# A change to a kernel

A Trainium2 kernel in raw Bass. Each change is traced through the code before it is run; then its result is given, and at the end why.

## The inputs

From the reference program:

~~~python
D_MODEL = 1024
BATCH = 1
SEQ = 128
DEPTH = 1
DEC_BATCH = 1
DEC_SEQ = 256
PAST_LEN = 128
GRID_W = 64
N_HEADS = 8
HEAD_DIM = 64
V_DIM = 2 * HEAD_DIM
AXIS_DIM = HEAD_DIM // 2
ROPE_THETA = 10000.0
N_FOURIER_GROUPS = 4
FOURIER_GROUP = D_MODEL // N_FOURIER_GROUPS
D_FF = 2816
N_EXPERTS = 8
TOP_K = 2
Q_BLOCK = 128
EPS = 1e-6
SUBLN_EPS = 1e-5
N_MOD = 6
LAMBDA_INIT_0 = 0.8 - 0.6 * math.exp(-0.3 * 0)
kernel_name = "hybrid_diffattn_fnet_prefix_diffusion_step"
F32 = jnp.float32
_drawn_inputs = setup_inputs
def setup_inputs(seed: int = 0) -> dict:
    key = jax.random.key(seed)
    ks = iter(jax.random.split(key, 40))
    nrm = lambda shape, s: jax.random.normal(next(ks), shape, F32) * s
    gain = lambda n: 1.0 + 0.02 * jax.random.normal(next(ks), (n,), F32)
    d = D_MODEL
    inv_d = d ** -0.5
    return {
        "x_prompt": nrm((BATCH, SEQ, d), 1.0),
        "x_sample": nrm((DEC_BATCH, DEC_SEQ, d), 1.0),
        "c": nrm((DEC_BATCH, d), 1.0),
        "cache_k_0": nrm((DEC_BATCH, PAST_LEN, N_HEADS, 2 * HEAD_DIM), 1.0),
        "cache_v_0": nrm((DEC_BATCH, PAST_LEN, N_HEADS, V_DIM), 1.0),
        "c_ctx": nrm((d,), 1.0),
        "ada_w_0": nrm((d, N_MOD * d), 0.5 * inv_d),
        "ada_b_0": nrm((N_MOD * d,), 0.02),
        "norm1_g_0": gain(d),
        "norm2_g_0": gain(d),
        "w_qkv_0": nrm((d, 3 * N_HEADS * 2 * HEAD_DIM), inv_d),
        "lambda_q1_0": nrm((HEAD_DIM,), 0.1),
        "lambda_k1_0": nrm((HEAD_DIM,), 0.1),
        "lambda_q2_0": nrm((HEAD_DIM,), 0.1),
        "lambda_k2_0": nrm((HEAD_DIM,), 0.1),
        "subln_g_0": gain(V_DIM),
        "w_o_0": nrm((N_HEADS * V_DIM, d), inv_d),
        "w_gu_0": nrm((d, 2 * D_FF), inv_d),
        "w_down_0": nrm((D_FF, d), D_FF ** -0.5),
        "ada_w_1": nrm((d, N_MOD * d), 0.5 * inv_d),
        "ada_b_1": nrm((N_MOD * d,), 0.02),
        "norm1_g_1": gain(d),
        "norm2_g_1": gain(d),
        "w_fourier_1": nrm((d, d), inv_d),
        "w_router_1": nrm((d, N_EXPERTS), inv_d),
        "w_gu_e_1": nrm((N_EXPERTS, d, 2 * D_FF), inv_d),
        "w_down_e_1": nrm((N_EXPERTS, D_FF, d), D_FF ** -0.5),
        "final_norm_g": gain(d),
    }
def setup_inputs(seed=0):
    import zlib
    import numpy as np
    out = dict(_drawn_inputs(seed))
    spreads = {}
    factors = {'norm1_g_0': 3.117,
     'norm2_g_0': 5.082,
     'lambda_k1_0': 3.571,
     'lambda_q2_0': 3.299,
     'lambda_k2_0': 4.447,
     'subln_g_0': 8.0,
     'norm1_g_1': 52.994,
     'norm2_g_1': 8.987,
     'final_norm_g': 9.599,
     'cache_k_0': 8.0,
     'cache_v_0': 8.0}
    for name, (base, spread) in spreads.items():
        noise = np.random.default_rng([zlib.crc32(name.encode()), seed]).standard_normal(out[name].shape)
        drawn = base * np.exp(spread * noise) if base else spread * noise
        out[name] = __import__('jax').numpy.asarray(drawn.astype(out[name].dtype))
    for name, factor in factors.items():
        out[name] = (out[name] * factor).astype(out[name].dtype)
    return out
~~~

## The kernel

This version passes the check below. Parts that the changes do not touch are left out, as marked.

~~~python
from contextlib import ExitStack
import numpy as np
import concourse.bass as bass
from concourse import mybir
F32 = mybir.dt.float32
F32R = mybir.dt.float32r
I32 = mybir.dt.int32
U32 = mybir.dt.uint32
ALU = mybir.AluOpType
ACT = mybir.ActivationFunctionType
AX = mybir.AxisListType
P = 128
D = 1024
# ... lines 14 to 19 stand in the diff
D_FF = 2816
N_EXP = 8
FFC = D_FF // 256
# ... lines 23 to 25 left out
SCALE = HD ** -0.5
HALF = 512
UNIT = 2048
RAW = 6
RING = 3
def ffn_units():
    out = []
    for c in range(FFC):
        out += [("gu", c, 0), ("gu", c, 1)]
        if c:
            out.append(("down", c - 1, 0))
# ... lines 37 to 61 stand in the diff
SPLIT_AT = [u for u, it in enumerate(STREAM) if it[0] != "ada"]
ADA_AT = [u for u, it in enumerate(STREAM) if it[0] == "ada"]
QKV0, WO0 = 0, len(QKV_UNITS)
FFN0 = WO0 + 4
WF0 = FFN0 + NU
# ... lines 67 to 70 left out
PER_PAIR = 2 * NU
# ... lines 72 to 78 left out
def build(nc, t):
    with ExitStack() as ctx:
        def sb(name, shape, dt=F32, stack=ctx):
            return stack.enter_context(nc.sbuf_tensor(name, shape, dt))
        def sem(name):
            return ctx.enter_context(nc.semaphore(name))
        ps = ctx.enter_context(nc.psum_tensor("ps", [P, 8, HALF], F32))
        raw = sb("raw", [P, RAW, UNIT])
# ... lines 87 to 93 stand in the diff
        tri = sb("tri", [P, P])
        ones = sb("ones", [P, 1])
# ... lines 96 to 100 left out
        modv = sb("modv", [P, 6, 2, KC, 2])
        mod_a = sb("mod_a", [P, 4, KC, 2])
# ... lines 103 to 153 left out
            return (sb("qT", [P, 2, TOK], F32, s), sb("kT", [P, 2, HALF], F32, s),
                    sb("prob", [P, 2, 2, TOK], F32, s), sb("amap", [P, 2, TOK], F32, s),
                    sb("aT", [P, 2, TOK], F32, s))
        h_hi, h_lo = over(phase_h)
        qT, kT, prob, amap, aT = over(phase_attn)
        def dense(s):
            sb("skip_h", [P, 2, KC, TOK], F32, s)
            h32 = sb("h32", [P, KC, TOK], F32, s)
# ... lines 162 to 171 left out
            with ExitStack() as q:
                ff_hi = sb("ff_hi", [P, 2, 2, TOK], F32R, q)
                ff_lo = sb("ff_lo", [P, 2, 2, TOK], F32R, q)
                tnh = sb("tnh", [P, 2, TOK], F32, q)
                hb = sb("hb", [P, 2, TOK], F32, q)
# ... lines 177 to 181 left out
        def one_or_other(s):
            with ExitStack() as q:
                xe = sb("xe", [P, 2, 2, KC, P], F32R, q)
            with ExitStack() as q:
                more = (sb("x_tok", [P, KC, P], F32, q), sb("x_hT", [P, 2, P], F32, q), sb("x_y", [P, D], F32, q))
# ... lines 187 to 199 left out
        qbuf = xn
        obuf = xn
        yacc = xn
        f_cos = xn
        final_g = mrow[:, 0:2, :].rearrange("p a n -> p (a n)")
        raw_loaded = [sem(f"raw_loaded{i}") for i in range(RAW)]
        hi_ready, lo_ready, unit_used, ada_used = map(sem, ("hi_ready", "lo_ready", "unit_used", "ada_used"))
# ... lines 207 to 219 stand in the diff
        o_sq, o_sum, o_ms, o_rs, on_ready = map(sem, ("o_sq", "o_sum", "o_ms", "o_rs", "on_ready"))
        gbc_ps, gbc_sb, proj_acc = map(sem, ("gbc_ps", "gbc_sb", "proj_acc"))
        tanh_ready, ffh_ready, ffhi_ready, fflo_ready, y_ps, y_added = map(
            sem, ("tanh_ready", "ffh_ready", "ffhi_ready", "fflo_ready", "y_ps", "y_added"))
        dft1_ps, dft1_act, dft1_dve, dft2_ps, ft_hi, ft_lo = map(
            sem, ("dft1_ps", "dft1_act", "dft1_dve", "dft2_ps", "ft_hi", "ft_lo"))
        logit_ps, logit_sb, r_neg, r_exp, mask_ready, pos_ps, pos_sb, gate_ready = map(
            sem, ("logit_ps", "logit_sb", "r_neg", "r_exp", "mask_ready", "pos_ps", "pos_sb", "gate_ready"))
        tokT_ps, tok_hi_ready, tok_lo_ready, zeroed = map(sem, ("tokT_ps", "tok_hi_ready", "tok_lo_ready", "zeroed"))
        cols_ready, sel_ready, selT_ps, selT_sb, rows_ps, rows_sb, xe_ps, xe_hi_ready, xe_lo_ready = map(
            sem, ("cols_ready", "sel_ready", "selT_ps", "selT_sb", "rows_ps", "rows_sb", "xe_ps", "xe_hi_ready",
# ... lines 231 to 262 left out
        def nth(i, j, c):
            return 2 * FFC * i + FFC * j + c
# ... lines 265 to 270 stand in the diff
                dst = slot_view(slot, kind)
                if kind == "ada":
# ... lines 273 to 284 left out
            for u, (kind, a, b) in enumerate(STREAM):
                if u >= RAW:
                    before = u - RAW
# ... lines 288 to 334 left out
        def wait_moe_loaded(eng, i, m):
            s = (MOE_U0 + m) % RAW
            more = moe_slot_total[s] * (m // PER_PAIR)
            eng.wait_ge(raw_loaded[s], moe_loaded[m % PER_PAIR] + more + moe_slot_total[s] * i)
        @block.gpsimd
        def _(pool):
            def load_bias(g):
# ... lines 342 to 348 stand in the diff
            load_bias(0)
            for r, name in enumerate(("lambda_q1_0", "lambda_k1_0", "lambda_q2_0", "lambda_k2_0")):
                pool.dma_start(lamv[:, r, :], t[name].partition_broadcast(P)).then_inc(lam_loaded, 16)
# ... lines 352 to 391 left out
            def norm_pool(n):
                for k in range(TILES):
                    pool.wait_ge(ssq_ready, 3 * n + k + 1)
                    pool.tensor_scalar(msq[:, n, k:k + 1], ssq[:, n, k:k + 1], 1.0 / D, EPS,
                                       ALU.mult, ALU.add).then_inc(msq_ready, 1)
                    pool.wait_ge(msq_ready, 3 * n + k + 1)
                    pool.tensor_tensor(rstd[:, n, k:k + 1], msq[:, n, k:k + 1], mhalf[:, 0:1],
                                       ALU.pow).then_inc(rstd_ready, 1)
# ... lines 400 to 410 stand in the diff
            pool.dma_start(iota[:], t["iota"]).then_inc(route_loaded, 16)
# ... lines 412 to 422 stand in the diff
                                   ALU.mult, ALU.add).then_inc(o_ms, 1)
                pool.wait_ge(o_ms, k + 1)
# ... lines 425 to 442 stand in the diff
            act.dma_start(ident[:], t["ident"]).then_inc(ident_loaded, 16)
            row = 0
            for name, n in (("c_ctx", 8), ("c", 8), ("norm1_g_0", 8), ("norm2_g_0", 8),
                            ("norm1_g_1", 8), ("norm2_g_1", 8), ("subln_g_0", 1)):
                src = t[name] if name != "c" else t[name].rearrange("b n -> (b n)")
                act.dma_start(vecs[row:row + n, :], src.rearrange("(k p) -> k p", p=P)).then_inc(vecs_loaded, 16)
# ... lines 449 to 451 left out
            def split_hi(s):
                u = SPLIT_AT[s]
                wait_loaded(act, u)
                if s >= RING:
                    act.wait_ge(unit_used, s - RING + 1)
                act.activation(ring_hi[:, s % RING, :], raw[:, u % RAW, :], ACT.Copy).then_inc(hi_ready, 1)
            def x_ready(n, k):
                if n == 0:
                    act.wait_ge(x_loaded, 32)
                else:
                    act.wait_ge(x_upd, 6 * n - 3 + k + 1)
            def norm_act(n, turned, split, gate_no):
                for k in range(TILES):
                    x_ready(n, k)
                    act.activation(xn[:, k, :], x[:, k, :], ACT.Square,
                                   accum_out=ssq[:, n, k:k + 1]).then_inc(ssq_ready, 1)
# ... lines 468 to 480 stand in the diff
                act.wait_ge(x_upd, 6 * q) if q else act.wait_ge(o_sb, 24)
                for j in range(4):
                    act.wait_ge(gbc_ps, 4 * q + j + 1)
# ... lines 484 to 486 left out
            act.activation(cond_t[:].rearrange("p c k -> p (c k)"), vecsT[:, 0:16], ACT.Tanh,
                           scale=0.5).then_inc(cond_tanh, 1)
# ... lines 489 to 495 stand in the diff
                if s + 2 < len(QKV_UNITS):
                    split_hi(QKV0 + s + 2)
# ... lines 498 to 512 left out
            def exps(i):
                n = P if i % 3 == 0 else TOK
                act.wait_ge(negmax, i + 1)
                if i >= 2:
                    act.wait_ge(a_ready, i - 1)
                for m in range(2):
                    ins = act.activation(prob[:, i % 2, m, 0:n], ps[:, 2 * (i % 2) + m, 0:n], ACT.Exp,
                                         bias=nmx[:, i % 2, m:m + 1], scale=SCALE,
                                         accum_out=sums[:, i % 2, m:m + 1])
                ins.then_inc(exp_done, 1)
            def map_turned(i):
                n = P if i % 3 == 0 else TOK
                act.wait_ge(aT_ps, i + 1)
                if i >= 2:
                    act.wait_ge(o_ps, i - 1)
# ... lines 528 to 556 stand in the diff
                    if c:
                        act.wait_ge(ffh_ready, 2 * c)
                    for j in range(2):
                        act.activation(tnh[:, j, :], ps[:, 2 * j, 0:TOK], ACT.Tanh, scale=0.5).then_inc(tanh_ready, 1)
                    if c >= 2:
                        act.wait_ge(unit_used, FFN0 + FFN_UNITS.index(("down", c - 2, 0)) + 1)
# ... lines 563 to 568 stand in the diff
                act.wait_ge(dft1_ps, n + 1)
# ... lines 570 to 577 stand in the diff
            for s in range(2):
                split_hi(WF0 + s + 2)
# ... lines 580 to 613 left out
            with act.Fori(0, PAIRS) as i:
# ... lines 615 to 620 left out
                for m in range(PER_PAIR + 1):
                    if m:
                        j, (kind, c, kh) = (m - 1) // NU, FFN_UNITS[(m - 1) % NU]
                        if kind == "gu" and kh == 1:
                            act.wait_ge(unit_used, MOE0 + m + PER_PAIR * i)
                            act.activation(et[:, par(j, c), :], ps[:, par(j, c), 0:256], ACT.Tanh,
                                           scale=0.5).then_inc(et_ready, 1)
# ... lines 628 to 679 left out
        def _(dve):
# ... lines 681 to 685 left out
            def split_lo(s):
                u = SPLIT_AT[s]
                dve.wait_ge(hi_ready, s + 1)
                dve.tensor_tensor(ring_lo[:, s % RING, :], raw[:, u % RAW, :],
                                  ring_hi[:, s % RING, :].bitcast(F32), ALU.subtract).then_inc(lo_ready, 1)
# ... lines 691 to 702 left out
            for r in range(2):
                dve.tensor_tensor_reduce(junk[:], lamv[:, 2 * r, :], lamv[:, 2 * r + 1, :], 1.0, 0.0,
                                         ALU.mult, ALU.add, lams[:, r:r + 1]).then_inc(lam_sum, 1)
                dve.wait_ge(lam_sum, r + 1)
            dve.wait_ge(lam_exp, 1)
            link(dve.tensor_scalar(lam[:], lams[:, 2:3], lams[:, 3:4], LAMBDA_INIT, ALU.subtract, ALU.add))
# ... lines 709 to 715 stand in the diff
                for c in range(2):
                    ins = dve.tensor_copy(
                        modv[:, g, :, :, c].rearrange("p v (h q) -> p (v h) q", h=2).rearrange("p j q -> p q j"),
                        src[:, :, :, c])
# ... lines 720 to 726 stand in the diff
                    dve.tensor_tensor(h_lo[:, :, k * P:(k + 1) * P], h32[:, :, k * P:(k + 1) * P],
                                      h_hi[:, :, k * P:(k + 1) * P].bitcast(F32), ALU.subtract).then_inc(hlo_ready, 1)
                return low
            def norm_dve(n, turned, split):
                gs, vs, gc, vc, row = NORMS[n]
                dve.wait_ge(modv_ready, max(gs, gc) + 1)
# ... lines 733 to 735 left out
                ins.then_inc(mod_a_ready, 1)
                dve.wait_ge(mod_a_ready, n + 1)
# ... lines 738 to 746 stand in the diff
                    if k:
                        low(k - 1)
                low(TILES - 1)
            norm_dve(0, 0, 0)
            def rope(n):
                buf = (qbuf, kbuf)[n // 2]
                for k in (1, 2):
# ... lines 754 to 761 left out
                    for f in range(2):
                        for a in range(2):
                            ins = dve.tensor_tensor(halves(g8(rope_b[:]))[:, :, a, f, :], halves(g8(xs))[:, :, a, 1 - f, :],
                                                    halves(table(sin))[:, :, a, f, :], ALU.mult)
# ... lines 766 to 789 stand in the diff
                link(dve.tensor_reduce(mx[:, i % 2, :], ps[:, 2 * (i % 2):2 * (i % 2) + 2, 0:n], AX.X, ALU.max))
                dve.tensor_scalar(nmx[:, i % 2, :], mx[:, i % 2, :], -SCALE, None, ALU.mult).then_inc(negmax, 1)
            def difference(i):
                n = P if i % 3 == 0 else TOK
                dve.wait_ge(exp_done, i + 1)
                link(dve.reciprocal(rs[:, i % 2, :], sums[:, i % 2, :]))
                link(dve.tensor_scalar(l1[:, i % 2:i % 2 + 1], rs[:, i % 2, 1:2], lam[:, 0:1], None, ALU.mult))
                link(dve.tensor_scalar(prob[:, i % 2, 1, 0:n], prob[:, i % 2, 1, 0:n], l1[:, i % 2:i % 2 + 1], None, ALU.mult))
                if i >= 2:
                    dve.wait_ge(aT_ps, i - 1)
                dve.scalar_tensor_tensor(amap[:, i % 2, 0:n], prob[:, i % 2, 0, 0:n], rs[:, i % 2, 0:1],
                                         prob[:, i % 2, 1, 0:n], ALU.mult, ALU.subtract).then_inc(a_ready, 1)
# ... lines 802 to 820 stand in the diff
                                  ALU.add).then_inc(o_sum, 1)
            for k in range(TILES):
                dve.wait_ge(o_rs, k + 1)
                dve.tensor_tensor(obuf[:, k, :].rearrange("p (h d) -> p h d", d=P),
                                  obuf[:, k, :].rearrange("p (h d) -> p h d", d=P),
                                  o_rstd[:, k, :].unsqueeze(2).to_broadcast([P, HEADS, P]),
                                  ALU.mult).then_inc(on_ready, 1)
            low = low_parts(1)
            for k in range(TILES):
                dve.wait_ge(xT_ps, 3 + k + 1)
                dve.wait_ge(o_sum, TILES)
                for q in range(2):
                    ins = dve.tensor_scalar(h32[:, 4 * q:4 * q + 4, k * P:(k + 1) * P],
# ... lines 834 to 841 stand in the diff
                for k in range(TILES):
                    if k < 2:
# ... lines 844 to 848 left out
                    cols = slice(n * HALF, (n + 1) * HALF)
                    link(dve.tensor_tensor(xn[:, k, cols], ps[:, n * 3 + k, :], gbc[:, COND[k], cols], ALU.mult))
                    dve.tensor_tensor(x[:, k, cols], x[:, k, cols], xn[:, k, cols], ALU.add).then_inc(x_upd, 1)
# ... lines 852 to 861 stand in the diff
                    dve.wait_ge(y_ps, 5 * c + n + 1)
                else:
                    dve.wait_ge(unit_used, FFN0 + FFN_UNITS.index(("down", c, 0)) + 1)
                dst = yacc[:, k, half * HALF:(half + 1) * HALF]
                if c == 0:
                    dve.tensor_copy(dst, ps[:, 4 + n % 3, :]).then_inc(y_added, 1)
# ... lines 868 to 882 stand in the diff
                        if c:
                            dve.wait_ge(fflo_ready, 2 * (c - 1) + j + 1)
                        link(dve.scalar_tensor_tensor(hb[:, j, :], tnh[:, j, :], 1.0, ps[:, 2 * j, 0:TOK],
# ... lines 886 to 904 stand in the diff
                for n in range(2):
                    for k in range(TILES):
                        cols = slice(n * HALF, (n + 1) * HALF)
                        link(dve.tensor_tensor(buf[:, k, cols], buf[:, k, cols], gbc[:, COND[k], cols], ALU.mult))
                        dve.tensor_tensor(x[:, k, cols], x[:, k, cols], buf[:, k, cols], ALU.add).then_inc(x_upd, 1)
# ... lines 910 to 977 left out
            for n in range(2 * TILES):
                dve.wait_ge(tok_hi_ready, n + 1)
                cols = slice((n % 2) * HALF, (n % 2 + 1) * HALF)
# ... lines 981 to 985 left out
            def combine(e, k):
                for half in range(2):
                    n = 2 * k + half
                    cols = slice(half * HALF, (half + 1) * HALF)
# ... lines 990 to 1037 left out
            with dve.If(blocks > 0):
                with dve.Fori(0, EXTRA) as b:
# ... lines 1040 to 1055 left out
                    for n in range(6):
                        k, half = n // 2, n % 2
                        cols = slice(half * HALF, (half + 1) * HALF)
# ... lines 1059 to 1071 left out
        def _(pe):
# ... lines 1073 to 1076 left out
            def ada_unit(g, k):
                n = KC * g + k
                u = ADA_AT[n]
                wait_loaded(pe, u)
                if k == 0 and g:
                    pe.wait_ge(modv_ready, g)
                for j in range(4):
                    ins = pe.matmul(ps[32 * j:32 * j + 32, 7, :], cond[:, k, :],
                                    raw[:, u % RAW, j * HALF:(j + 1) * HALF], start=(k == 0), stop=(k == KC - 1))
                ins.then_inc(ada_used, 1)
# ... lines 1087 to 1093 stand in the diff
            pe.transpose(ps[:, 6, 0:49], vecs[:], ident[0:49, 0:49]).then_inc(vecsT_ps, 1)
            pe.wait_ge(cond_ready, 1)
# ... lines 1096 to 1109 stand in the diff
                    for q in range(KC):
                        ins = pe.transpose(ps[:, 2 * k + q // 4, (q % 4) * P:(q % 4 + 1) * P],
                                           xn[:, k, q * P:(q + 1) * P], ident[:])
                    ins.then_inc(xT_ps, 1)
# ... lines 1114 to 1126 stand in the diff
                pe.wait_ge(lo_ready, first + s + 1)
                slot = (first + s) % RING
                for k in range(TILES):
                    if hsem is not None:
                        pe.wait_ge(hsem, hbase + k + 1)
                    for q in range(4):
                        kc = kh * 4 + q
                        cols = slice(k * P, (k + 1) * P)
# ... lines 1135 to 1139 left out
                ins.then_inc(unit_used, 1)
            for s, (_, n, kh) in enumerate(QKV_UNITS):
# ... lines 1142 to 1161 stand in the diff
                h, k = i // 3, i % 3
                pe.wait_ge(qT_sb, h + 1)
                pe.wait_ge(kT_sb, h + 1)
                if i >= 2:
                    pe.wait_ge(exp_done, i - 1)
                keys = slice(0, P) if k == 0 else slice(P, HALF)
                for m in range(2):
                    rows = slice(HD * m, HD * m + HD)
                    ins = pe.matmul(ps[:, 2 * (i % 2) + m, 0:(P if k == 0 else TOK)],
                                    qT[rows, h % 2, k * P:(k + 1) * P], kT[rows, h % 2, keys], start=True, stop=True)
                ins.then_inc(score_ps, 1)
            def turn_map(i):
                pe.wait_ge(a_ready, i + 1)
                if i:
                    pe.wait_ge(aT_sb, i)
                for b in range(1 if i % 3 == 0 else 3):
                    ins = pe.transpose(ps[:, 4, b * P:(b + 1) * P], amap[:, i % 2, b * P:(b + 1) * P], ident[:])
                ins.then_inc(aT_ps, 1)
            def values(i):
                h, k = i // 3, i % 3
                cols = slice(h * P, (h + 1) * P)
                pe.wait_ge(aT_sb, i + 1)
                if i:
# ... lines 1185 to 1202 stand in the diff
            def projection(first, w, hsem, hbase):
                for s in range(4):
                    n, kh = s // 2, s % 2
                    project(first, n, kh, s, 3 * n, proj_acc, 4 * w + 2 * n, hsem if s == 0 else None, hbase)
            pe.wait_ge(h32_ready, 6)
# ... lines 1208 to 1210 left out
            pe.wait_ge(hlo_ready, 9)
            for s, (kind, c, kh) in enumerate(FFN_UNITS):
                pe.wait_ge(lo_ready, FFN0 + s + 1)
                slot = (FFN0 + s) % RING
                if kind == "gu":
                    if kh == 0 and c:
                        pe.wait_ge(ffh_ready, 2 * c)
                    for q in range(4):
                        for b in range(4):
                            w = q * HALF + (b % 2) * 256 + (b // 2) * P
                            cols = slice(w, w + P)
# ... lines 1222 to 1224 left out
                else:
# ... lines 1226 to 1228 left out
                    for n in range(6):
# ... lines 1230 to 1232 left out
                        for j in range(2):
                            cols = slice(k * P, (k + 1) * P)
                            w = slice(j * D + half * HALF, j * D + (half + 1) * HALF)
                            ins = mm3(ps[:, 4 + n % 3, :], ff_hi[:, c % 2, j, cols], ff_lo[:, c % 2, j, cols],
                                      ring_hi[:, slot, w], ring_lo[:, slot, w], j == 0, j == 1)
# ... lines 1238 to 1248 stand in the diff
                if n >= 6:
                    pe.wait_ge(dft1_act if n % 2 == 0 else dft1_dve, (n - 6) // 2 + 1)
# ... lines 1251 to 1256 left out
            for q in range(KC):
                cols = slice(q * P, (q + 1) * P)
# ... lines 1259 to 1267 left out
            pe.wait_ge(ft_lo, KC)
            projection(WF0, 1, None, 0)
# ... lines 1270 to 1275 stand in the diff
                for q in range(KC):
                    ins = pe.matmul(ps[:, 6, k * N_EXP:(k + 1) * N_EXP], h32[:, q, k * P:(k + 1) * P], wr[:, q, :],
# ... lines 1278 to 1441 left out
def shape_constants():
    f = np.float32
    rows = 256 // 64
    row = np.repeat(np.arange(rows), 64).astype(f)
# ... lines 1446 to 1450 left out
    def wave(n):
        a = 2 * np.pi * (np.outer(np.arange(n), np.arange(n)) % n) / n
        return np.cos(a), np.sin(a)
    c256, s256 = wave(256)
# ... lines 1455 to 1460 stand in the diff
        "rope_sin": (np.sin(ang) * sign).astype(f),
        "dft_ch": (np.concatenate([c256, s256], axis=1) / 16).astype(f),
# ... lines 1463 to 1480 left out
~~~

## The check

Each version is built for the chip and then run in the instruction-level simulator with its race detector on. The run must end, and the outputs must be finite and agree with the reference within bounds. A version can fail by a data race, a semaphore race, a deadlock, NaN or inf, wrong values, a read of memory that it has not written, or a refusal by the build. The simulator fills memory that was never written with NaN and refuses most reads of bytes that still belong to an earlier tile. The race detector takes semaphore waits and drains, with what follows from them, as order. Queue order serves between TensorE's matmuls and transposes, except in the row-tile case below; on another engine it does not order a compute instruction's write after an earlier compute instruction's read, whatever the distance. It also counts as data races, when nothing orders them, two engines on one PSUM bank and 32-partition quadrant, reads included; two matmuls from different row tiles of one tiling mode into one bank and quadrant; and two Pool instructions in which different Q7 cores both read or both write the same 16 partitions, the cores being counted from each operand's start partition. A wait on an engine's compute instruction covers its earlier compute instructions. Most reads of SBUF or PSUM bytes last written under another tensor's name are refused, padding included.

## Change 1, to the kernel above

~~~diff
--- before.py
+++ after.py
@@ -14,6 +14,7 @@
 KC = D // P
 TILES = 3
 TOK = TILES * P
+GATE_GROUPS = (1, 2, 4, 5)
 COND = (0, 1, 1)
 HEADS = 8
 HD = 64
@@ -37,25 +38,20 @@
     return out + [("down", FFC - 1, 0)]
 FFN_UNITS = ffn_units()
 NU = len(FFN_UNITS)
-def ada_slots(steps, groups, double):
-    todo = [(g, k) for g in groups for k in range(KC)]
-    out = []
-    for s in range(steps):
-        n = 2 if s < double else 1
-        out.append(todo[:n])
-        todo = todo[n:]
-    assert not todo
-    return out
 QKV_UNITS = [("qkv", n, kh) for n in range(6) for kh in range(2)]
-QKV_ADA = ada_slots(len(QKV_UNITS), (1, 2), 4)
-FFN_ADA = ada_slots(NU, (3, 4, 5), 0)
+ITEMS = HEADS * TILES
+def ada_at(item):
+    n = 2 * (item - 1)
+    return [(1 + m // KC, m % KC) for m in (n, n + 1)] if 0 <= n < 5 * KC else []
+def ada_complete(item):
+    before = ada_at(item - 1)
+    return before[1][0] if before and before[1][1] == KC - 1 else None
 def stream_before_experts():
     s = [("ada", 0, k) for k in range(KC)]
-    for u, more in zip(QKV_UNITS, QKV_ADA):
-        s += [u] + [("ada", g, k) for g, k in more]
+    s += QKV_UNITS
+    s += [("ada", g, k) for g in range(1, 6) for k in range(KC)]
     s += [("wo", n, kh) for n in range(2) for kh in range(2)]
-    for u, more in zip(FFN_UNITS, FFN_ADA):
-        s += [(u[0], u[1], u[2])] + [("ada", g, k) for g, k in more]
+    s += FFN_UNITS
     s += [("wf", n, kh) for n in range(2) for kh in range(2)]
     return s
 STREAM = stream_before_experts()
@@ -87,7 +83,9 @@
         ring_hi = sb("ring_hi", [P, RING, UNIT], F32R)
         ring_lo = sb("ring_lo", [P, RING, UNIT], F32R)
         x = sb("x", [P, TILES, D])
-        mrow = sb("mrow", [P, 3, HALF])
+        mrow = sb("mrow", [P, 2, HALF])
+        gates = sb("gates", [P, HALF])
+        lane = sb("lane", [P, 6])
         gbc = sb("gbc", [P, 2, D])
         ident = sb("ident", [P, P])
         iota = sb("iota", [P, P])
@@ -207,13 +205,14 @@
         x_loaded, vecs_loaded, ident_loaded, lam_loaded = map(sem, ("x_loaded", "vecs_loaded", "ident_loaded", "lam_loaded"))
         rope_loaded, cache_loaded, dft_loaded, route_loaded, final_g_loaded = map(
             sem, ("rope_loaded", "cache_loaded", "dft_loaded", "route_loaded", "final_g_loaded"))
+        lane_loaded, gates_ready = map(sem, ("lane_loaded", "gates_ready"))
         bias_loaded = [sem(f"bias_loaded{g}") for g in range(6)]
         const_ready, vecsT_ps, vecsT_sb, cond_tanh, cond_ready, vch, lam_exp, lam_sum = map(
             sem, ("const_ready", "vecsT_ps", "vecsT_sb", "cond_tanh", "cond_ready", "vch", "lam_exp", "lam_sum"))
         mrow_ready, modT_ps, modv_ready, mod_a_ready = map(
             sem, ("mrow_ready", "modT_ps", "modv_ready", "mod_a_ready"))
-        ssq_ready, msq_ready, rstd_ready, xn_ready, xT_ps, h32_ready, hhi_ready, hlo_ready, x_upd = map(
-            sem, ("ssq_ready", "msq_ready", "rstd_ready", "xn_ready", "xT_ps", "h32_ready", "hhi_ready", "hlo_ready", "x_upd"))
+        ssq_ready, msq_ready, rstd_ready, xn_ready, xT_ps, h32_ready, h32_upper, hhi_ready, hlo_ready, x_upd = map(
+            sem, ("ssq_ready", "msq_ready", "rstd_ready", "xn_ready", "xT_ps", "h32_ready", "h32_upper", "hhi_ready", "hlo_ready", "x_upd"))
         qkv_acc, qkv_sb, rope_done, ctx_stored = map(sem, ("qkv_acc", "qkv_sb", "rope_done", "ctx_stored"))
         qkT_ps, qT_sb, kT_sb, score_ps, negmax, exp_done, a_ready, aT_ps, aT_sb, o_ps, o_sb = map(
             sem, ("qkT_ps", "qT_sb", "kT_sb", "score_ps", "negmax", "exp_done", "a_ready", "aT_ps", "aT_sb", "o_ps", "o_sb"))
@@ -265,6 +264,7 @@
         def down_used(i, j, c):
             jj, cc = (j, c - 2) if c >= 2 else (j - 1, c - 2 + FFC)
             return MOE0 + NU * jj + FFN_UNITS.index(("down", cc, 0)) + 1 + PER_PAIR * i
+        NORMS = ((0, 0, 0, 1, 16), (1, 1, 2, 0, 24), (3, 0, 3, 1, 32), (4, 1, 5, 0, 40))
         @block.sync
         def _(sp):
             def load(slot, kind, a, b, source=None, loaded=raw_loaded):
@@ -342,7 +342,7 @@
                 b = t[f"ada_b_{g // 3}"]
                 for j in range(4):
                     src = b[(g % 3) * UNIT + j * HALF:(g % 3) * UNIT + (j + 1) * HALF]
-                    pool.dma_start(mrow[32 * j:32 * j + 32, g % 3, :],
+                    pool.dma_start(mrow[32 * j:32 * j + 32, g % 2, :],
                                    src.partition_broadcast(32)).then_inc(bias_loaded[g], 16)
             pool.memset(mhalf[:], -0.5).then_inc(const_ready, 1)
             pool.memset(ones[:], 1.0).then_inc(const_ready, 1)
@@ -400,11 +400,11 @@
             pool.wait_ge(const_ready, 2)
             norm_pool(0)
             load_bias(1)
-            load_bias(2)
             for c, name in enumerate(("rope_cos", "rope_sin")):
                 pool.dma_start((cos, sin)[c][:], t[name].rearrange("(t p) n -> p t n", p=P)).then_inc(rope_loaded, 16)
             for c, name in enumerate(("cache_k_0", "cache_v_0")):
                 pool.dma_start(gbc[:, c, :], t[name].rearrange("b p h d -> (b p) (h d)")).then_inc(cache_loaded, 16)
+            pool.dma_start(lane[:], t["lane"]).then_inc(lane_loaded, 16)
             pool.dma_start(dft_ch[:], t["dft_ch"].rearrange("(k p) n -> p k n", p=P)).then_inc(dft_loaded, 16)
             pool.dma_start(dft_p[:], t["dft_p"].rearrange("p (k n) -> p k n", k=2)).then_inc(dft_loaded, 16)
             pool.dma_start(dft_s[:], t["dft_s"].rearrange("(k p) (c n) -> p k c n", p=P, c=2)).then_inc(dft_loaded, 16)
@@ -412,11 +412,14 @@
             pool.dma_start(tri[:], t["tri"]).then_inc(route_loaded, 16)
             pool.dma_start(wr[:], t["w_router_1"].rearrange("(k p) n -> p k n", p=P)).then_inc(route_loaded, 16)
             pool.wait_ge(modv_ready, 1)
-            load_bias(3)
+            load_bias(2)
             pool.wait_ge(qkv_sb, 3 * 3 + 1)
             pool.dma_start(t["k_ctx"], kbuf[:, 0, :]).then_inc(ctx_stored, 16)
             pool.wait_ge(qkv_sb, 3 * 5 + 1)
             pool.dma_start(t["v_ctx"], v[:, 0, :]).then_inc(ctx_stored, 16)
+            for g in range(3, 6):
+                pool.wait_ge(modv_ready, g - 1)
+                load_bias(g)
             for k in range(TILES):
                 pool.wait_ge(o_sum, k + 1)
                 pool.tensor_scalar(o_msq[:, k, :], o_ssq[:, k, :], 1.0 / P, SUBLN_EPS,
@@ -425,18 +428,14 @@
                 pool.tensor_tensor(o_rstd[:, k, :], o_msq[:, k, :], mhalf[:, 0:HEADS],
                                    ALU.pow).then_inc(o_rs, 1)
             norm_pool(1)
-            pool.wait_ge(gbc_ps, 4)
-            load_bias(4)
-            pool.wait_ge(gbc_ps, 8)
-            load_bias(5)
+            pool.wait_ge(modv_ready, 6)
+            pool.dma_start(final_g, t["final_norm_g"].partition_broadcast(P)).then_inc(final_g_loaded, 16)
             norm_pool(2)
             norm_pool(3)
             pool.wait_ge(tokT_ps, 2 * TILES)
             for buf in (acc[:], y_hi[:].bitcast(F32), y_lo[:].bitcast(F32), selT[:, 1, :].bitcast(F32), gate_col[:]):
                 pool.memset(buf, 0.0).then_inc(zeroed, 1)
             further_blocks()
-            pool.wait_ge(gbc_ps, 16)
-            pool.dma_start(final_g, t["final_norm_g"].partition_broadcast(P)).then_inc(final_g_loaded, 16)
             norm_pool(4)
         @block.scalar
         def _(act):
@@ -468,13 +467,27 @@
                 for k in range(TILES):
                     act.wait_ge(rstd_ready, 3 * n + k + 1)
                     act.activation(xn[:, k, :], x[:, k, :], ACT.Copy, scale=rstd[:, n, k:k + 1]).then_inc(xn_ready, 1)
+                modulate(n, turned)
                 if gate_no is not None:
                     spread_gate(gate_no)
                 if split is not None:
-                    high_parts(turned, split)
-            def high_parts(turned, split):
+                    high_parts(turned, split, n)
+            def modulate(n, turned):
+                gs, vs = NORMS[n][0:2]
+                act.wait_ge(mod_a_ready, n + 1)
+                for k in range(TILES):
+                    act.wait_ge(xT_ps, 3 * turned + k + 1)
+                    for q in range(4, KC):
+                        ins = act.activation(h32[:, q, k * P:(k + 1) * P],
+                                             ps[:, 2 * k + 1, (q - 4) * P:(q - 3) * P], ACT.Identity,
+                                             scale=mod_a[:, n, q, COND[k]:COND[k] + 1],
+                                             bias=modv[:, gs, vs, q, COND[k]:COND[k] + 1])
+                    ins.then_inc(h32_upper, 1)
+            def high_parts(turned, split, norm_no):
                 for k in range(TILES):
                     act.wait_ge(h32_ready, 3 * turned + k + 1)
+                    if norm_no is not None:
+                        act.wait_ge(h32_upper, 3 * norm_no + k + 1)
                     act.activation(h_hi[:, :, k * P:(k + 1) * P], h32[:, :, k * P:(k + 1) * P],
                                    ACT.Copy).then_inc(hhi_ready, 1)
             def spread_gate(q):
@@ -489,7 +502,7 @@
             act.wait_ge(lam_sum, 2)
             act.activation(lams[:, 2:4], lams[:, 0:2], ACT.Exp).then_inc(lam_exp, 1)
             norm_act(0, 0, None, None)
-            high_parts(0, 0)
+            high_parts(0, 0, 0)
             split_hi(QKV0)
             split_hi(QKV0 + 1)
             for s in range(len(QKV_UNITS) + 1):
@@ -528,29 +541,26 @@
                 act.activation(aT[:, i % 2, 0:n], ps[:, 4, 0:n], ACT.Copy).then_inc(aT_sb, 1)
             keys_turned(0)
             exps(0)
-            for i in range(24):
+            for i in range(ITEMS + 1):
+                if 1 <= i:
+                    map_turned(i - 1)
+                if i + 1 < ITEMS:
+                    exps(i + 1)
                 if i % 3 == 1 and i // 3 + 1 < HEADS:
                     keys_turned(i // 3 + 1)
-                if i + 1 < 24:
-                    exps(i + 1)
-                map_turned(i)
+                if ITEMS - 2 <= i < ITEMS:
+                    split_hi(WO0 + i - (ITEMS - 2))
             act.wait_ge(ctx_stored, 32)
             for k in range(TILES):
                 act.wait_ge(o_sb, 24)
                 act.activation(kbuf[:, k, :], obuf[:, k, :], ACT.Square).then_inc(o_sq, 1)
-            split_hi(WO0)
-            split_hi(WO0 + 1)
             spread_gate(0)
-            high_parts(1, 1)
-            for s in range(2):
-                split_hi(WO0 + s + 2)
+            high_parts(1, 1, None)
+            for s in range(WO0 + 2, FFN0 + 2):
+                split_hi(s)
             norm_act(1, 2, None, 1)
-            high_parts(2, 2)
-            split_hi(FFN0)
-            split_hi(FFN0 + 1)
+            high_parts(2, 2, 1)
             for s in range(NU + 1):
-                if s + 2 < NU:
-                    split_hi(FFN0 + s + 2)
                 if s and FFN_UNITS[s - 1][0] == "gu" and FFN_UNITS[s - 1][2] == 1:
                     c = FFN_UNITS[s - 1][1]
                     act.wait_ge(unit_used, FFN0 + s)
@@ -563,6 +573,10 @@
                     for j in range(2):
                         act.wait_ge(ffh_ready, 2 * c + j + 1)
                         act.activation(ff_hi[:, c % 2, j, :], hb[:, j, :], ACT.Copy).then_inc(ffhi_ready, 1)
+                if s + 2 < NU:
+                    split_hi(FFN0 + s + 2)
+            split_hi(WF0)
+            split_hi(WF0 + 1)
             norm_act(2, 3, None, 2)
             for n in range(0, 12, 2):
                 k, g = n // 4, n % 4
@@ -570,8 +584,6 @@
                 act.wait_ge(xT_ps, 3 * 3 + 3)
                 act.activation(f_cos[:, k, g * 256:(g + 1) * 256], ps[:, n % 6, 0:256], ACT.Copy)
                 act.activation(f_sin[:, k, g * 256:(g + 1) * 256], ps[:, n % 6, 256:512], ACT.Copy).then_inc(dft1_act, 1)
-            split_hi(WF0)
-            split_hi(WF0 + 1)
             for k in range(KC):
                 act.wait_ge(dft2_ps, k + 1)
                 act.activation(h_hi[:, k, :], ps[:, k % 6, 0:TOK], ACT.Copy).then_inc(ft_hi, 1)
@@ -709,7 +721,18 @@
             def ada_rows_out(g):
                 dve.wait_ge(ada_used, KC * (g + 1))
                 dve.wait_ge(bias_loaded[g], 64)
-                dve.tensor_tensor(mrow[:, g % 3, :], ps[:, 7, :], mrow[:, g % 3, :], ALU.add).then_inc(mrow_ready, 1)
+                dve.tensor_tensor(mrow[:, g % 2, :], ps[:, 7, :], mrow[:, g % 2, :], ALU.add).then_inc(mrow_ready, 1)
+                if g in GATE_GROUPS:
+                    n = GATE_GROUPS.index(g)
+                    dve.wait_ge(mrow_ready, g + 1)
+                    if n == 0:
+                        dve.wait_ge(lane_loaded, 16)
+                        ins = dve.tensor_scalar(gates[:], mrow[:, g % 2, :], lane[:, g:g + 1], None, ALU.mult)
+                    else:
+                        dve.wait_ge(gates_ready, n)
+                        ins = dve.scalar_tensor_tensor(gates[:], mrow[:, g % 2, :], lane[:, g:g + 1], gates[:],
+                                                       ALU.mult, ALU.add)
+                    ins.then_inc(gates_ready, 1)
             def ada_cols_out(g):
                 dve.wait_ge(modT_ps, g + 1)
                 src = ps[:, 7, :].rearrange("p (q j r) -> p q j r", q=4, j=4)
@@ -720,7 +743,6 @@
                 ins.then_inc(modv_ready, 1)
             ada_rows_out(0)
             ada_cols_out(0)
-            NORMS = ((0, 0, 0, 1, 16), (1, 1, 2, 0, 24), (3, 0, 3, 1, 32), (4, 1, 5, 0, 40))
             def low_parts(split):
                 def low(k):
                     dve.wait_ge(hhi_ready, 3 * split + k + 1)
@@ -738,9 +760,9 @@
                 low = low_parts(split) if split is not None else (lambda k: None)
                 for k in range(TILES):
                     dve.wait_ge(xT_ps, 3 * turned + k + 1)
-                    for q in range(KC):
+                    for q in range(4):
                         ins = dve.tensor_scalar(h32[:, q, k * P:(k + 1) * P],
-                                                ps[:, 2 * k + q // 4, (q % 4) * P:(q % 4 + 1) * P],
+                                                ps[:, 2 * k, q * P:(q + 1) * P],
                                                 mod_a[:, n, q, COND[k]:COND[k] + 1],
                                                 modv[:, gs, vs, q, COND[k]:COND[k] + 1], ALU.mult, ALU.add)
                     ins.then_inc(h32_ready, 1)
@@ -766,24 +788,18 @@
                     link(ins)
                     dve.tensor_tensor(xs, rope_a[:], rope_b[:], ALU.add).then_inc(rope_done, 1)
                     dve.wait_ge(rope_done, 2 * n + k)
-            def ada_events(plan, step):
-                return [g for s, more in enumerate(plan) if s == step for g, k in more if k == KC - 1]
             split_lo(QKV0)
             split_lo(QKV0 + 1)
             for s in range(len(QKV_UNITS) + 2):
-                for g in ada_events(QKV_ADA, s - 2):
-                    ada_cols_out(g)
                 if s + 2 < len(QKV_UNITS):
                     split_lo(QKV0 + s + 2)
                 if 2 <= s < 10 and s % 2 == 0:
                     rope(s // 2 - 1)
-                for g in ada_events(QKV_ADA, s - 1):
-                    ada_rows_out(g)
             def queries_turned(h):
                 dve.wait_ge(qkT_ps, h + 1)
                 if h >= 2:
                     dve.wait_ge(score_ps, 3 * (h - 1))
-                dve.tensor_copy(qT[:, h % 2, :], ps[:, 7, 0:TOK]).then_inc(qT_sb, 1)
+                dve.tensor_copy(qT[:, h % 2, :], ps[:, 5, 0:TOK]).then_inc(qT_sb, 1)
             def row_max(i):
                 n = P if i % 3 == 0 else TOK
                 dve.wait_ge(score_ps, i + 1)
@@ -802,19 +818,25 @@
             def out_rows(i):
                 h, k = i // 3, i % 3
                 dve.wait_ge(o_ps, i + 1)
-                dve.tensor_copy(obuf[:, k, h * P:(h + 1) * P], ps[:, 5, k * P:(k + 1) * P]).then_inc(o_sb, 1)
+                dve.tensor_copy(obuf[:, k, h * P:(h + 1) * P], ps[:, 5, TOK:HALF]).then_inc(o_sb, 1)
             queries_turned(0)
             row_max(0)
-            for i in range(24):
+            for i in range(ITEMS + 2):
+                if i < ITEMS:
+                    difference(i)
+                if i + 1 < ITEMS:
+                    row_max(i + 1)
+                group = ada_complete(i)
+                if group is not None:
+                    ada_rows_out(group)
+                if i >= 2:
+                    out_rows(i - 2)
+                if group is not None:
+                    ada_cols_out(group)
                 if i % 3 == 1 and i // 3 + 1 < HEADS:
                     queries_turned(i // 3 + 1)
-                if i + 1 < 24:
-                    row_max(i + 1)
-                difference(i)
-                if i:
-                    out_rows(i - 1)
-            out_rows(23)
-            split_lo_wo = [WO0, WO0 + 1]
+                if ITEMS - 2 <= i < ITEMS:
+                    split_lo(WO0 + i - (ITEMS - 2))
             for k in range(TILES):
                 dve.wait_ge(o_sq, k + 1)
                 dve.tensor_reduce(o_ssq[:, k, :], kbuf[:, k, :].rearrange("p (h d) -> p h d", d=P), AX.X,
@@ -834,8 +856,6 @@
                                             ps[:, 2 * k + q, :].rearrange("p (q n) -> p q n", q=4),
                                             sub_g[:, 0:1], None, ALU.mult)
                 ins.then_inc(h32_ready, 1)
-            for s in split_lo_wo:
-                split_lo(s)
             for k in range(TILES):
                 low(k)
             def add_projection(w, n, first):
@@ -852,10 +872,15 @@
             split_lo(WO0 + 2)
             split_lo(WO0 + 3)
             add_projection(0, 0, WO0)
+            split_lo(FFN0)
+            split_lo(FFN0 + 1)
             add_projection(0, 1, WO0)
             norm_dve(1, 2, 2)
-            split_lo(FFN0)
-            split_lo(FFN0 + 1)
+            def low_hidden(c):
+                for j in range(2):
+                    dve.wait_ge(ffhi_ready, 2 * c + j + 1)
+                    dve.tensor_tensor(ff_lo[:, c % 2, j, :], hb[:, j, :], ff_hi[:, c % 2, j, :].bitcast(F32),
+                                      ALU.subtract).then_inc(fflo_ready, 1)
             def add_y(c, n):
                 k, half = n // 2, n % 2
                 if n < 5:
@@ -868,15 +893,9 @@
                 else:
                     dve.wait_ge(y_added, 6 * (c - 1) + n + 1)
                     dve.tensor_tensor(dst, ps[:, 4 + n % 3, :], dst, ALU.add).then_inc(y_added, 1)
-            for s in range(NU + 2):
-                for g in ada_events(FFN_ADA, s - 2):
-                    ada_cols_out(g)
-                if s + 2 < NU:
-                    split_lo(FFN0 + s + 2)
-                prev = FFN_UNITS[s - 1] if 1 <= s <= NU else None
-                down = s < NU and FFN_UNITS[s][0] == "down"
-                silu = prev is not None and prev[0] == "gu" and prev[2] == 1
-                if silu:
+            for s in range(NU + 1):
+                prev = FFN_UNITS[s - 1] if s else None
+                if prev is not None and prev[0] == "gu" and prev[2] == 1:
                     c = prev[1]
                     for j in range(2):
                         dve.wait_ge(tanh_ready, 2 * c + j + 1)
@@ -886,19 +905,16 @@
                                                       ALU.add, ALU.mult))
                         dve.scalar_tensor_tensor(hb[:, j, :], hb[:, j, :], 0.5, ps[:, 2 * j + 1, 0:TOK],
                                                  ALU.mult, ALU.mult).then_inc(ffh_ready, 1)
-                if down:
-                    for n in range(3):
-                        add_y(FFN_UNITS[s][1], n)
-                if silu:
-                    for j in range(2):
-                        dve.wait_ge(ffhi_ready, 2 * c + j + 1)
-                        dve.tensor_tensor(ff_lo[:, c % 2, j, :], hb[:, j, :], ff_hi[:, c % 2, j, :].bitcast(F32),
-                                          ALU.subtract).then_inc(fflo_ready, 1)
-                if down:
-                    for n in range(3, 6):
-                        add_y(FFN_UNITS[s][1], n)
-                for g in ada_events(FFN_ADA, s - 1):
-                    ada_rows_out(g)
+                    for n in range(6 if c else 0):
+                        if n == 3:
+                            low_hidden(c)
+                        add_y(c - 1, n)
+                    if c == 0:
+                        low_hidden(c)
+                if s + 2 < NU:
+                    split_lo(FFN0 + s + 2)
+            for n in range(6):
+                add_y(FFC - 1, n)
             dve.wait_ge(y_added, 6 * FFC)
             dve.wait_ge(gbc_sb, 8)
             def add_gated(buf):
@@ -1087,7 +1103,7 @@
             def ada_turn(g):
                 pe.wait_ge(mrow_ready, g + 1)
                 for q in range(4):
-                    ins = pe.transpose(ps[:, 7, q * P:(q + 1) * P], mrow[:, g % 3, q * P:(q + 1) * P], ident[:])
+                    ins = pe.transpose(ps[:, 7, q * P:(q + 1) * P], mrow[:, g % 2, q * P:(q + 1) * P], ident[:])
                 ins.then_inc(modT_ps, 1)
             pe.wait_ge(ident_loaded, 16)
             pe.wait_ge(vecs_loaded, 7 * 16)
@@ -1096,14 +1112,6 @@
             for k in range(KC):
                 ada_unit(0, k)
             ada_turn(0)
-            def ada_step(plan, s):
-                if 1 <= s <= len(plan):
-                    for g, k in plan[s - 1]:
-                        if k == KC - 1:
-                            ada_turn(g)
-                if s < len(plan):
-                    for g, k in plan[s]:
-                        ada_unit(g, k)
             def turn_rows(ordinal, ready, base):
                 for k in range(TILES):
                     pe.wait_ge(ready, base + k + 1)
@@ -1114,13 +1122,13 @@
             def spread_gate(q):
                 layer, second = q // 2, q % 2
                 g = 3 * layer + 1 + second
-                pe.wait_ge(mrow_ready, g + 1)
+                pe.wait_ge(gates_ready, GATE_GROUPS.index(g) + 1)
                 for n in range(4):
                     if n or q:
                         pe.wait_ge(gbc_sb, 4 * q + n)
                     c, half = n // 2, n % 2
-                    row = 32 * (2 * second + half) + c
-                    pe.matmul(ps[:, 6, :], ident[:, row:row + 1].to_broadcast([P, P]), mrow[:, g % 3, :],
+                    row = 32 * (2 * second + half) + 2 * g + c
+                    pe.matmul(ps[:, 6, :], ident[:, row:row + 1].to_broadcast([P, P]), gates[:],
                               start=True, stop=True).then_inc(gbc_ps, 1)
             turn_rows(0, xn_ready, 0)
             def project(first, n, kh, s, banks, acc_sem, acc_base, hsem, hbase):
@@ -1142,20 +1150,17 @@
                 if kh == 0 and n >= 2:
                     pe.wait_ge(qkv_sb, 3 * (n - 1))
                 project(QKV0, n, kh, s, (n % 2) * 3, qkv_acc, 2 * n, hlo_ready if s == 0 else None, 0)
-                ada_step(QKV_ADA, s)
-            ada_step(QKV_ADA, len(QKV_UNITS))
             def turn_heads(h):
                 if h:
                     pe.wait_ge(qT_sb, h)
                     pe.wait_ge(kT_sb, h)
                 else:
-                    pe.wait_ge(modv_ready, 3)
                     pe.wait_ge(qkv_sb, 18)
                     pe.wait_ge(rope_done, 8)
                     pe.wait_ge(cache_loaded, 32)
                 cols = slice(h * P, (h + 1) * P)
                 for k in range(TILES):
-                    pe.transpose(ps[:, 7, k * P:(k + 1) * P], qbuf[:, k, cols], ident[:])
+                    pe.transpose(ps[:, 5, k * P:(k + 1) * P], qbuf[:, k, cols], ident[:])
                     pe.transpose(ps[:, 6, k * P:(k + 1) * P], kbuf[:, k, cols], ident[:])
                 pe.transpose(ps[:, 6, TOK:HALF], gbc[:, 0, cols], ident[:]).then_inc(qkT_ps, 1)
             def scores(i):
@@ -1185,18 +1190,24 @@
                     pe.wait_ge(o_sb, i)
                 vs = [v[:, 0, cols]] if k == 0 else [v[:, 1, cols], v[:, 2, cols], gbc[:, 1, cols]]
                 for b, vb in enumerate(vs):
-                    ins = pe.matmul(ps[:, 5, k * P:(k + 1) * P], aT[:, i % 2, b * P:(b + 1) * P], vb,
+                    ins = pe.matmul(ps[:, 5, TOK:HALF], aT[:, i % 2, b * P:(b + 1) * P], vb,
                                     start=(b == 0), stop=(b == len(vs) - 1))
                 ins.then_inc(o_ps, 1)
             turn_heads(0)
             scores(0)
-            for i in range(24):
+            for i in range(ITEMS + 2):
+                if i + 1 < ITEMS:
+                    scores(i + 1)
+                if 1 <= i <= ITEMS:
+                    turn_map(i - 1)
+                if ada_complete(i) is not None:
+                    ada_turn(ada_complete(i))
+                if i >= 2:
+                    values(i - 2)
                 if i % 3 == 1 and i // 3 + 1 < HEADS:
                     turn_heads(i // 3 + 1)
-                if i + 1 < 24:
-                    scores(i + 1)
-                turn_map(i)
-                values(i)
+                for g, k in ada_at(i):
+                    ada_unit(g, k)
             pe.wait_ge(o_sb, 24)
             turn_rows(1, on_ready, 0)
             spread_gate(0)
@@ -1238,11 +1249,10 @@
                         if n < 5:
                             ins.then_inc(y_ps, 1)
                 ins.then_inc(unit_used, 1)
-                ada_step(FFN_ADA, s)
-            ada_step(FFN_ADA, NU)
             turn_rows(3, xn_ready, 6)
             spread_gate(2)
             pe.wait_ge(h32_ready, 12)
+            pe.wait_ge(h32_upper, 9)
             pe.wait_ge(dft_loaded, 48)
             for n in range(12):
                 k, g = n // 4, n % 4
@@ -1270,6 +1280,7 @@
             turn_rows(4, xn_ready, 9)
             spread_gate(3)
             pe.wait_ge(h32_ready, 15)
+            pe.wait_ge(h32_upper, 12)
             pe.wait_ge(gbc_sb, 16)
             pe.wait_ge(route_loaded, 48)
             for k in range(TILES):
@@ -1455,6 +1466,7 @@
     c128, s128 = wave(128)
     return {
         "ident": np.eye(128, dtype=f),
+        "lane": (np.arange(128)[:, None] % 32 // 2 == np.arange(6)[None, :]).astype(f),
         "iota": np.tile(np.arange(128, dtype=f), (128, 1)),
         "tri": np.triu(np.ones((128, 128), f), 1),
         "rope_cos": np.cos(ang).astype(f),
~~~

### Trace

1. The hunks, in order.
- `GATE_GROUPS`, `ITEMS` = 24, `ada_at`, `ada_complete`: ada groups 1 to 5 move in `STREAM` between the QKV and wo units.
- `mrow` goes from 3 to 2 slots; new `gates` [P, 512] and `lane` [P, 6]; new semaphores `lane_loaded`, `gates_ready`, `h32_upper`; `NORMS` moves up.
- Pool: bias slot `g % 2`, the `lane` DMA, bias loads 2 to 5 gated on `modv_ready`, `final_g` after `modv_ready` 6.
- ACT: `modulate` writes `h32` chunks 4 to 7 from bank 2k+1; the attention loop is skewed; `split_hi` calls move.
- DVE: `gates` accumulation; `norm_dve` keeps chunks 0 to 3 from bank 2k; `queries_turned` reads bank 5 instead of 7; `out_rows` reads `ps[:, 5, TOK:HALF]`; attention and FFN loops are reordered.
- PE: `spread_gate` reads `gates`; `turn_heads` writes q to bank 5 and loses the `modv_ready` 3 wait; `values` writes `ps[:, 5, TOK:HALF]`; ada work enters the attention loop; two `h32_upper` waits.
- `shape_constants` gains `lane`.

2. Space. `mrow` loses 2048 bytes per partition, `gates` adds 2048, `lane` adds 24. The growth is small and the total cannot be formed from the printed lines.

3. `modulate` in norm 0. Do ACT and DVE meet on a bank? DVE reads `ps[:, 2 * k, ...]` (banks 0, 2, 4), ACT reads `ps[:, 2 * k + 1, ...]` (banks 1, 3, 5); both wait `xT_ps` 3·turned+k+1. The banks are disjoint. `mod_a` is covered by `act.wait_ge(mod_a_ready, n + 1)`, and `modv` through DVE's earlier wait on `modv_ready`. The Trainium skill, "ScalarE: Activation LUTs", states that scale and bias may be per-partition pointer operands, so both operands are legal. ACT's own read of `h32` in `high_parts` follows `wait_ge(h32_upper, 3 * norm_no + k + 1)`. All of `modulate` precedes the first `hhi_ready` increment, and `project` waits `hlo_ready`, which follows `hhi_ready`; the PE's next writes to those banks therefore come after ACT's reads. The counts 9 and 12 match three increments for each of norms 0 to 2 and 0 to 3.

4. Ada schedule. `ada_at(1)` = (1,0),(1,1); `ada_at(4)` = (1,6),(1,7); `ada_at(20)` = (5,6),(5,7); `ada_at(21)` has n = 40 and is empty. `ada_complete` gives groups 1 to 5 at trips 5, 9, 13, 17, 21. Is there a cycle at trip 5? PE: `scores(6)`, `turn_map(4)`, `ada_turn(1)` waits `mrow_ready` 2. DVE: `difference(5)`, `row_max(6)` needs `score_ps` 7, already issued; `ada_rows_out(1)` needs `ada_used` 16 from PE trip 4. Then `out_rows(3)` needs `values(3)`, which follows `ada_turn(1)`; `ada_cols_out(1)` gives `modv_ready` 2, which `ada_unit(2, 0)` awaits later in the same trip. Every wait is met. Bank 7 alternates by `ada_used`, `mrow_ready`, `modT_ps`, `modv_ready`. The removed `modv_ready` 3 wait guarded bank 7, which `turn_heads` no longer touches. The SP waits that free `raw` slots are left out.

5. `mrow` slots. `load_bias(2)` into slot 0 waits `modv_ready` 1, which follows `modT_ps` 1 and so the transposes of group 0. `load_bias(3)` into slot 1 waits `modv_ready` 2; that increment sits on DVE after the `gates` read of slot 1, and a wait covers the engine's earlier instructions. `final_g` spans slots 0 and 1 and waits `modv_ready` 6, past every reader now that `spread_gate` reads `gates`. `gates` is first written whole at n = 0, after `lane_loaded` 16. Closed.

6. Skewed attention waits. `difference(i)` waits `aT_ps` i−1, from `turn_map(i-2)` in PE trip i−1. `map_turned(i)` waits `o_ps` i−1, from `values(i-2)` in PE trip i. `turn_map(i)` in trip i+1 waits `aT_sb` i, from `map_turned(i-1)` in ACT trip i. `scores(i+1)` waits `exp_done` i, from `exps(i-1)` in ACT trip i−2. Each producer stands in an earlier or equal trip and ahead of its consumer's dependants, so no cycle forms. The body of `keys_turned` is left out.

7. Bank 5 now holds q transposes in columns 0:384 and the attention output in columns 384:512, both over all 128 partitions. The Trainium skill, "PSUM — Partial Sum Buffer", states that two engines on one bank and quadrant collide even at disjoint columns, and the check counts this as a race. Each pair is taken in turn.
- `turn_heads(0)` follows `qkv_sb` 18, past the projection's use of bank 5.
- Trip 1: `turn_heads(1)` waits `qT_sb` 1, so `queries_turned(0)` is done; no `out_rows` has been enabled yet.
- Trip 2: `values(0)` against `queries_turned(1)`. `scores(3)` comes first and waits `qT_sb` 2, so the read is finished.
- Trip 3: `values(1)` waits `o_sb` 1, after `out_rows(0)`.
- Trip 4: `values(2)` waits `o_sb` 2 and increments `o_ps` to 3. `turn_heads(2)` follows at once, since 4 % 3 == 1.

8. Is `turn_heads(2)` ordered with `out_rows(2)`? Its only waits are `pe.wait_ge(qT_sb, h)` and `pe.wait_ge(kT_sb, h)` with h = 2. `qT_sb` 2 comes from `queries_turned(1)` in DVE trip 1, `kT_sb` 2 from `keys_turned(1)` in ACT trip 1; both precede `out_rows(2)`. The highest `o_sb` value that the PE has awaited is 2, and `out_rows(2)` makes it 3; the wait for 3 stands in `values(3)`, one trip later. In the other direction, DVE trip 4 runs `difference(4)` (`exp_done` 5, `aT_ps` 3), `row_max(5)` (`score_ps` 6) and then `out_rows(2)` (`o_ps` 3). All these increments come from instructions that precede the transposes on the PE queue; `qkT_ps` 3 is awaited only afterwards, in `queries_turned(2)`. So `pe.transpose(ps[:, 5, k * P:(k + 1) * P], ...)` and `dve.tensor_copy(..., ps[:, 5, TOK:HALF])` have no order either way. The same pair recurs at trips 7, 10, 13, 16 and 19, the last being `turn_heads(7)` against `out_rows(17)`. This is a bank conflict on every schedule.

9. `spread_gate`. `lane[:, g]` keeps rows 2g and 2g+1 of each 32-row block, and `row` picks 32·j + 2g + c; for g = 5, j = 3, c = 1 that is row 107, in range. The value is right only if column r of `cond` holds condition r % 2 up to r = 11. The lines that build `cond` are left out.

10. Later places. `split_hi(WO0)` at trip 22 has s = 12 and waits `unit_used` 10, met by the QKV units; the last ada unit was consumed at trip 20. In the FFN loop `low_hidden(c)` waits `ffhi_ready`, which needs only `ffh_ready` from the same DVE trip and the `unit_used` of down c−2. `add_y` totals 6·10 + 6 = 66 = `6 * FFC`. `split_hi(WF0)` waits `unit_used` WF0−2, which the FFN units supply. These come after attention trip 4 in any case.

11. Weighing. Steps 3 to 6 close on printed waits, and nothing before attention trip 4 shows a fault. Step 8 gives an unordered PE write and DVE read on bank 5, certain on every schedule and decided by fully printed lines. The `cond` question of step 9 could only show at the end, as values. The forecast is a data race on PSUM bank 5 between `turn_heads(2)` and `out_rows(2)`.

Verdict before the run: it fails with a data race (chance of passing: 3 in 100).

### Result

The version failed with a data race.

~~~text
PsumBankConflict: PSUM bank conflict (core 0): DVE READ(ps) and the earlier PE WRITE(ps) both use PSUM bank 5, partitions 0-31, and nothing orders them: the earlier instruction is PE instruction #563 and engine DVE is only synchronized with PE instructions through #558.
Prior Instruction I-6027 :  PE Matmult out=[dt.float32@ps_set+2816:[[4096, 128], [1, 128]]] in=[dt.float32@ident_set:[[128, 128], [1, 128]], dt.float32@xn_set+2304:[[3072, 128], [1, 128]]] start_tensor_calc=True stop_tensor_calc=True is_transpose=True tile_size=(128, 128) tile_position=(0, 0) 
Current Instruction I-3576 : DVE TensorCopy wait:S[o_ps]>=3 out=[dt.float32@xn_set+2048:[[3072, 128], [1, 128]]] in=[dt.float32@ps_set+2944:[[4096, 128], [1, 128]]]  update:S[o_sb]++1
~~~

## Trying a fix

Step 8 found this fault. PE write `ps_set+2816` is the k = 2 transpose of `turn_heads(2)`; DVE read `ps_set+2944`, waiting `o_ps` 3, is `out_rows(2)`. The repair needs `turn_heads(h)` to wait for `o_sb` 3h-3, which also covers the six later recurrences.

~~~diff
--- before.py
+++ after.py
@@ -1155,4 +1155,6 @@
                     pe.wait_ge(qT_sb, h)
                     pe.wait_ge(kT_sb, h)
+                    if h >= 2:
+                        pe.wait_ge(o_sb, 3 * h - 3)
                 else:
                     pe.wait_ge(qkv_sb, 18)
~~~

`turn_heads(h)` runs in trip 3h-2 after `values(3h-4)`, whose copy raises `o_sb` to 3h-3. On DVE that copy stands ahead of `queries_turned(h)` and needs only work already queued on PE, also in trip 13 with its ada group, so no cycle forms. The next `values` follows `scores(3h)`, which awaits `qT_sb` h+1. The remaining risk is a hidden fault: the left-out rows of `cond` that `gates` relies on, and the reordered FFN loop. Chance of passing: 82 in 100.

The patched version passed the check.

The pass confirms the added `o_sb` wait; the patched version was not run on a chip. It cures the fault. The wait also holds the k transposes into bank 6, which do not touch bank 5, and the PE work queued behind them. "six later recurrences" is false: five follow, at trips 7 to 19. "needs only work already queued on PE" is false too: `difference(3h-2)`, ahead of that copy, awaits `exp_done` 3h-1, raised on ACT, and in trip 13 `ada_rows_out(3)` awaits `bias_loaded[3]`, raised by a DMA from Pool. Neither depends on PE work behind the new wait, so the conclusion that no cycle forms stands.

## Why change 1 failed

The Trainium skill, "PSUM — Partial Sum Buffer", states that two engines on one bank and quadrant collide even at disjoint columns, with an error status and mostly wrong reads. A chip would be harmed whenever the two overlap. Before the change the q transposes used bank 7 and the attention output bank 5, so from `turn_heads(1)` on the waits on its own readers were enough.

The trace in hindsight. Step 8 decided it. A recount finds the waits of step 6, the trips 4 to 19 and `out_rows(17)` of step 8 right. One detail of step 8 is inexact: it places all the awaited increments on the PE queue, but `exp_done` 5 is raised by `exps(4)` on ACT. That instruction depends on no PE work later than trip 3, so the conclusion stands. Steps 4 and 6 rested on left-out lines (the SP waits, `keys_turned`), and step 9 on the unprinted `cond`. The patched version keeps `lane`, `gates` and `spread_gate` unchanged and passed, which settles the `cond` doubt and the space doubt of step 2 for this check.

To carry over. When a change moves a second user into free columns of a PSUM bank, pair each access of one engine to that bank with each access of another engine, and find the wait that orders them, one way or the other. For a PE write, compare trip by trip the highest count of the other user's evacuation semaphore that the PE has awaited with the count that its copies reach. Disjoint columns give two engines no protection within one bank and quadrant.
